# A change to a kernel

A Trainium2 kernel in Tile for eight cores. Each change is traced through the code before it is run; then its result is given, and at the end why.

## The inputs

From the reference program:

~~~python
D_MODEL = 1024
BATCH = 1
SEQ = 1024
DEPTH = 2
CHUNK = 64
Q_BLOCK = 128
RMS_EPS = 1e-6
ROPE_BASE = 10000.0
RET_HEADS = 8
RET_QK_DIM = D_MODEL // RET_HEADS
RET_V_DIM = 2 * RET_QK_DIM
RET_QK_WIDTH = RET_HEADS * RET_QK_DIM
RET_WIDTH = RET_HEADS * RET_V_DIM
RET_IN = 2 * RET_QK_WIDTH + 2 * RET_WIDTH
MLA_HEADS = 8
MLA_NOPE = 128
MLA_ROPE = 64
MLA_V = 128
MLA_WIDTH = MLA_HEADS * MLA_V
Q_LORA = 384
KV_LORA = 256
MLA_IN = Q_LORA + MLA_WIDTH
kernel_name = 'yoco_retention_mla_sandwich'
_drawn_inputs = setup_float32
def setup_float32(seed: int = 0) -> dict:
    key = jax.random.key(0)
    ks = jax.random.split(key, 20)
    n_a = DEPTH // 2
    n_b = DEPTH - n_a
    f32 = jnp.float32
    def w(k, shape, fan_in):
        return jax.random.normal(k, shape, f32) * (fan_in ** -0.5)
    def gain(k, shape):
        return 1.0 + 0.02 * jax.random.normal(k, shape, f32)
    return {
        'x': jax.random.normal(ks[0], (BATCH, SEQ, D_MODEL), f32),
        'g_pre_a': gain(ks[1], (n_a, D_MODEL)),
        'w_in_a': w(ks[2], (n_a, D_MODEL, RET_IN), D_MODEL),
        'gn_gain_a': gain(ks[3], (n_a, RET_WIDTH)),
        'w_out_a': w(ks[4], (n_a, RET_WIDTH, D_MODEL), RET_WIDTH),
        'g_post_a': gain(ks[5], (n_a, D_MODEL)),
        'g_kv': gain(ks[6], (D_MODEL,)),
        'w_kv_a': w(ks[7], (D_MODEL, KV_LORA + MLA_ROPE), D_MODEL),
        'g_kv_lat': gain(ks[8], (KV_LORA,)),
        'w_uk': w(ks[9], (KV_LORA, MLA_HEADS * MLA_NOPE), KV_LORA),
        'w_uv': w(ks[10], (KV_LORA, MLA_WIDTH), KV_LORA),
        'g_pre_b': gain(ks[11], (n_b, D_MODEL)),
        'w_in_b': w(ks[12], (n_b, D_MODEL, MLA_IN), D_MODEL),
        'g_q_lat': gain(ks[13], (n_b, Q_LORA)),
        'w_uq': w(ks[14], (n_b, Q_LORA, MLA_HEADS * (MLA_NOPE + MLA_ROPE)), Q_LORA),
        'w_out_b': w(ks[15], (n_b, MLA_WIDTH, D_MODEL), MLA_WIDTH),
        'g_post_b': gain(ks[16], (n_b, D_MODEL)),
    }
def setup_float32(seed=0):
    import zlib
    import numpy as np
    out = dict(_drawn_inputs(seed))
    spreads = {}
    factors = {'gn_gain_a': 3.107,
     'g_post_a': 2.823,
     'g_kv': 3.754,
     'g_kv_lat': 3.33,
     'g_pre_b': 3.41,
     'g_q_lat': 5.023,
     'g_post_b': 4.973}
    for name, (base, spread) in spreads.items():
        noise = np.random.default_rng([zlib.crc32(name.encode()), seed]).standard_normal(out[name].shape)
        drawn = base * np.exp(spread * noise) if base else spread * noise
        out[name] = __import__('jax').numpy.asarray(drawn.astype(out[name].dtype))
    for name, factor in factors.items():
        out[name] = (out[name] * factor).astype(out[name].dtype)
    return out
def setup_inputs():
    return {k: jnp.asarray(v).astype(jnp.bfloat16) for k, v in setup_float32(0).items()}
~~~

## The kernel

This version passes the check below. Parts that the changes do not touch are left out, as marked.

~~~python
import numpy as np
import ml_dtypes
import concourse.bass as bass
from concourse import mybir
from concourse.kernels.custom_comms.mesh import (
    tile_mesh_alltoall_device,
)
from concourse.libnrt import (
    PhysicalAddress,
    get_dma_mask_from_physical,
    logical_to_physical_core_id,
)
F32 = mybir.dt.float32
BF = mybir.dt.bfloat16
F16 = mybir.dt.float16
ALU = mybir.AluOpType
ACT = mybir.ActivationFunctionType
AX = mybir.AxisListType
GROUPS = [list(range(8))]
EPS = 1e-6
def input_shard_spec():
    return {}
def _tables():
    S, P = 1024, 128
# ... lines 25 to 29 left out
    qs = np.exp(log_g[:, None] * loc[None])[:, :, None]
    ks = np.exp(-log_g[:, None] * loc[None])[:, :, None] * 128.0 ** -0.5
# ... lines 32 to 49 left out
    return percore, scales, rt, cst, ident.astype(np.float16)
def gather0(tc, dsts, srcs):
    def phys(lg, node):
        return logical_to_physical_core_id(lg, node, trn_type="TRN2")
    route = get_dma_mask_from_physical
    with tc.collective(replica_groups=GROUPS, shared_outs=dsts, sems=len(dsts)) as cc:
        for arm in tc.SwitchCoreId([mybir.EngineType.Pool], n=256):
            rank = arm.logical % 8
            node = arm.node_id_4 & 1
            base = arm.logical - rank
            if rank:
                to = phys(base, node)
                pa = PhysicalAddress.from_phys(to)
                for d, s, sem in zip(dsts, srcs, cc.sems):
                    cc.remote_dma(d[:, rank - 1], s, remote_sem=sem, pid=pa.pnc, routing_id=pa.rid,
                                  dma_engine_mask=route(arm.pa.phys, to))
            else:
                cc.wait_entry_barrier(synchronizes=dsts)
                n = sum(bin(route(phys(base + r, node), arm.pa.phys)).count("1") for r in range(1, 8))
                for d, sem in zip(dsts, cc.sems):
                    cc.wait_inc(sem, n, acquire=[d])
def kernel(tc, ins, outs):
    nc = tc.nc
    out = outs[0]
    percore, scales, rt, cst, id16 = _tables()
    NPC = percore.shape[2]
# ... lines 76 to 88 left out
    xo = wp.tile([128, 1024], BF, name="xo")
    xs = [wp.tile([128, 1024], BF, name=f"x{j}", tag=f"x{j}") for j in range(8)]
    cstt = wp.tile([128, 256], BF, name="cstt")
    ident, mask = cstt[:, 0:128], cstt[:, 128:256]
    idh = wp.tile([128, 128], F16, name="idh")
    pc = wp.tile([128, NPC], F32, name="pc")
    psc = wp.tile([128, 8], F32, name="psc")
    rtt = wp.tile([128, 8, 2, 64], F16, name="rtt")
    gpa = wp.tile([128, 8], BF, name="gpa")
    wraw = [wp.tile([128, 4, 768], BF, name=f"wraw{k}", tag=f"wr{k}") for k in range(2)]
    def load_win(a, n):
        rows = wia[a * 128:(a + n) * 128, :].rearrange("(k p) c -> p k c", p=128)
        if n == 1:
            for lo, nb, b0, c in ((256, 3, 1, 256), (0, 6, 0, 128)):
                nc.sync.dma_start(
                    out=wraw[a // 4][:, a % 4, lo:lo + 2 * c].rearrange("p (b c) -> p b c", b=2),
                    in_=rows.rearrange("p k (b c) -> p (k b) c", b=nb)[:, b0:b0 + 2, bass.ds(pid * c, c)])
        else:
            for lo, src, c in ((256, 2048, 256), (512, 4096, 256), (0, 0, 128), (128, 1024, 128)):
                nc.sync.dma_start(out=wraw[a // 4][:, a % 4:a % 4 + n, lo:lo + c], in_=rows[:, :, src:src + 8 * c][:, :, bass.ds(pid * c, c)])
    def load_x(j, eng=nc.sync):
        eng.dma_start(out=xs[j][:], in_=x2[j * 128:(j + 1) * 128, :])
    nc.scalar.dma_start(out=cstt[:], in_=d_cst[:, :])
    load_x(0, nc.scalar)
    load_x(1, nc.scalar)
    g8 = wp.tile([8, 128], BF, name="g8")
# ... lines 115 to 127 left out
    gng = wp.tile([128, 2], BF, name="gng")
    gkv = wp.tile([128, 8], BF, name="gkv")
    gpb = wp.tile([128, 8], BF, name="gpb")
    gql = wp.tile([128, 3], BF, name="gql")
    gkl = wp.tile([128, 2], BF, name="gkl")
    gpoa = wp.tile([128, 1024], BF, name="gpoa")
    gpob = wp.tile([128, 1024], BF, name="gpob")
# ... lines 135 to 139 left out
    wka = wp.tile([128, 8, 320], BF, name="wka")
    nc.sync.dma_start(out=wka[:], in_=ins["w_kv_a"].rearrange("(k p) c -> p k c", p=128))
    wib3 = ins["w_in_b"][0].rearrange("(k p) c -> p k c", p=128)
    wibq = wp.tile([128, 8, 384], BF, name="wibq")
    nc.sync.dma_start(out=wibq[:], in_=wib3[:, :, 0:384])
    wuq = wp.tile([128, 3, 8, 192], BF, name="wuq")
    nc.sync.dma_start(out=wuq[:], in_=ins["w_uq"][0].rearrange("(k p) (h c) -> p k h c", p=128, h=8))
    woa = [xp.tile([128, 4, 1024], BF, name=f"woa{k}") for k in range(4)]
# ... lines 148 to 153 left out
    wibg = wp.tile([128, 8, 1024], BF, name="wibg")
    wuk, wuv, wob = [], [], []
    def late_loads():
        for nm, lst, base in (("w_uk", wuk, 0), ("w_uv", wuv, 1)):
            t = wp.tile([128, 2, 1024], BF, name=nm, tag=f"wr{base}")
            nc.sync.dma_start(out=t[:], in_=ins[nm].rearrange("(a p) c -> p a c", p=128))
            lst.extend([t[:, 0, :], t[:, 1, :]])
    def later_loads(after):
        for a in range(2):
            hold(nc.sync.dma_start(out=wibg[:, 4 * a:4 * a + 4, :], in_=wib3[:, 4 * a:4 * a + 4, 384:1408]), after)
        for h in range(8):
            t = wp.tile([128, 1024], BF, name=f"wob{h}", tag=f"x{h}")
            d = nc.sync.dma_start(out=t[:], in_=ins["w_out_b"][0][h * 128:(h + 1) * 128, :])
            hold(d, after)
            wob.append(t)
        d = nc.sync.dma_start(out=gpob[:], in_=ins["g_post_b"][0:1, :].to_broadcast([128, 1024]))
        hold(d, after)
    def hold(d, after):
        tc.add_manual_dep(d.ins, after.ins.name, mybir.DependencyInfo(mybir.DependencyClass.Sync, mybir.DependencyReason.DATA), reason="load after exchange")
    neghalf = wp.tile([128, 8], F32, name="neghalf")
    nc.gpsimd.memset(neghalf[:], -0.5)
    def rsqrt(o, i):
        return nc.gpsimd.tensor_tensor(out=o, in0=i, in1=neghalf[:, 0:1], op=ALU.pow)
    def rsqrt_of(o, i, c, tag, op=ALU.add):
        m = sp.tile([128, 1], F32, name="m" + tag)
        if op == ALU.add and not isinstance(c, float):
            nc.gpsimd.tensor_tensor(out=m[:], in0=i, in1=c, op=op)
        else:
            nc.gpsimd.tensor_scalar(out=m[:], in0=i, scalar1=c, scalar2=None, op0=op)
        return rsqrt(o, m[:])
    gnf = wp.tile([128, 2], F32, name="gnf")
    r8 = wp.tile([128, 8], F32, name="r8")
    sq8 = wp.tile([128, 8], F32, name="sq8")
    sk8 = wp.tile([128, 8], F32, name="sk8")
    rh8 = wp.tile([128, 8], F32, name="rh8")
    ss8 = wp.tile([128, 8], F32, name="ss8")
    ms8 = wp.tile([128, 8], F32, name="ms8")
    ms4 = wp.tile([128, 8], F32, name="ms4")
    def stats(j0, j1):
        c = slice(j0, j1)
        for j in range(j0, j1):
            junk = ap_.tile([128, 1024], BF, name="junk", bufs=1)
# ... lines 196 to 205 left out
    win = [xp.tile([128, 768], F16, name=f"win{k}") for k in range(8)]
    ysend = wp.tile([128, 8, 256], F16, name="ysend")
    yin = wp.tile([128, 8, 256], F16, name="yin")
    ps_cm = tc.psum_pool(name="ps", bufs=1)
    pp = ps_cm.__enter__()
    BUFS = {"A": 2, "B": 1, "C": 2, "D": 1, "E": 1, "F": 1}
    def bank(shape, dt, name, tag):
        return pp.tile(shape, dt, name=name, tag=tag, bufs=BUFS[tag])
    if True:
        xT, pqk, pvg, ev, Rs = {}, {}, {}, {}, {}
        def transposes(j):
            p = bank([128, 8, 128], BF, "xTp", "C")
            for k in range(8):
                mm = nc.tensor.transpose(p[:, k, :], xs[j][:, k * 128:(k + 1) * 128], ident)
            xT[j] = xp.tile([128, 8, 128], BF, name=f"xT{j % 4}", tag=f"xT{j % 4}")
            (nc.scalar.copy if j >= 5 else nc.vector.tensor_copy)(out=xT[j][:], in_=p[:])
            return mm
        def alloc(j):
            pqk[j] = bank([128, 256], F32, "pqk", "E" if j == 1 else "B")
            pvg[j] = bank([128, 512], F32, "pvg", "A")
        def project(j, k, part):
            if part >= 2:
                c = slice(256 * (part - 2), 256 * (part - 1))
                return nc.tensor.matmul(pvg[j][:, c], lhsT=xT[j][:, k, :], rhs=win[k][:, 256 * (part - 1):256 * part], start=(k == 0), stop=(k == 7))
            if part == 0:
                return nc.tensor.matmul(pqk[j][:], lhsT=xT[j][:, k, :], rhs=win[k][:, 0:256], start=(k == 0), stop=(k == 7))
            else:
                nc.tensor.matmul(pvg[j][:], lhsT=xT[j][:, k, :], rhs=win[k][:, 256:768], start=(k == 0), stop=(k == 7))
        qrs = {}
        def evac(j):
            if j < 2:
                evac_vg(j)
                evac_qk(j)
            else:
                evac_qk(j)
                evac_vg(j)
        def evac_qk(j):
            qk = ap_.tile([128, 2, 2, 64], F16, name="qk")
            nc.scalar.activation(out=qk[:, 0].rearrange("p a b -> p (a b)"), in_=pqk[j][:, 0:128], func=ACT.Copy, scale=sq8[:, j:j + 1])
            nc.scalar.activation(out=qk[:, 1].rearrange("p a b -> p (a b)"), in_=pqk[j][:, 128:256], func=ACT.Copy, scale=sk8[:, j:j + 1])
            evac_rope(j, qk)
        def evac_vg(j):
            v = ap_.tile([128, 256], F16, name="v", bufs=4)
            nc.scalar.activation(out=v[:], in_=pvg[j][:, 0:256], func=ACT.Copy, scale=r8[:, j:j + 1])
            th = ap_.tile([128, 256], F16, name="th")
            nc.scalar.activation(out=th[:], in_=pvg[j][:, 256:512], func=ACT.Tanh, scale=rh8[:, j:j + 1])
            u = ap_.tile([128, 256], F32, name="u", bufs=4)
            nc.vector.scalar_tensor_tensor(out=u[:], in0=th[:], scalar=1.0, in1=pvg[j][:, 256:512], op0=ALU.add, op1=ALU.mult)
            ev[j] = (v, u)
        def evac_rope(j, qk):
            t1 = ap_.tile([128, 2, 2, 64], F16, name="t1")
            t2 = ap_.tile([128, 2, 2, 64], F16, name="t2")
            qr = ap_.tile([128, 2, 2, 64], F16, name="qr", bufs=4)
            cosb = rtt[:, j, 0:1, :].to_broadcast([128, 4, 64])
            sinb = rtt[:, j, 1:2, :].to_broadcast([128, 4, 64])
            f4 = "p a b c -> p (a b) c"
            nc.vector.tensor_tensor(out=t1[:].rearrange(f4), in0=qk[:].rearrange(f4), in1=cosb, op=ALU.mult)
            nc.vector.tensor_tensor(out=t2[:].rearrange(f4), in0=qk[:].rearrange(f4), in1=sinb, op=ALU.mult)
            nc.vector.tensor_tensor(out=qr[:, :, 0], in0=t1[:, :, 0], in1=t2[:, :, 1], op=ALU.subtract)
            nc.vector.tensor_tensor(out=qr[:, :, 1], in0=t1[:, :, 1], in1=t2[:, :, 0], op=ALU.add)
            qrs[j] = qr
        ph = {}
        def phase1(j):
            qr = qrs[j]
            qkTp = bank([128, 2, 128], F16, "qkTp", "C")
            for a in range(2):
                nc.tensor.transpose(qkTp[:, a, :], qr[:, a].rearrange("p a b -> p (a b)"), idh[:])
            qkT = ap_.tile([128, 2, 128], F16, name="qkT")
            (nc.scalar.copy if j >= 5 else nc.vector.tensor_copy)(out=qkT[:], in_=qkTp[:])
            ph[j] = qkT
        def phase1b(j):
            (v, u), qr = ev[j], qrs[j]
            qkT = ph[j]
            sT = bank([128, 128], F32, "sT", "D" if j < 7 else "B")
            mm = nc.tensor.matmul(sT[:], lhsT=qkT[:, 1, :], rhs=qkT[:, 0, :], start=True, stop=True)
            if j < 7:
                R = bank([128, 256], F32, "R", "F")
                if j > 0:
                    nc.tensor.matmul(R[:], lhsT=idh[:], rhs=Rs[j][:], start=True, stop=False)
                nc.tensor.matmul(R[:], lhsT=qr[:, 1].rearrange("p a b -> p (a b)"), rhs=v[:], start=(j == 0), stop=True)
                Rs[j + 1] = ap_.tile([128, 256], F16, name="Rsb")
                nc.scalar.activation(out=Rs[j + 1][:], in_=R[:], func=ACT.Copy, scale=psc[:, 2:3])
            PT = ap_.tile([128, 128], F16, name="PT")
            nc.vector.tensor_tensor(out=PT[:], in0=sT[:], in1=pc[:, 0:128], op=ALU.mult)
            ph[j] = (qkT, PT)
            return mm
        def phase2(j):
            v, u = ev[j]
            qkT, PT = ph[j]
            O = bank([128, 256], F32, "O", "E" if j < 7 else "A")
            if j > 0:
                nc.tensor.matmul(O[:], lhsT=qkT[:, 0, :], rhs=Rs[j][:], start=True, stop=False)
            mm = nc.tensor.matmul(O[:], lhsT=PT[:], rhs=v[:], start=(j == 0), stop=True)
            st = sp.tile([128, 6], F32, name="st")
            nc.vector.bn_stats(out=st[:], in_=O[:])
            mv = sp.tile([128, 2], F32, name="mv")
            nc.vector.bn_aggr(out=mv[:], in_=st[:])
            ve = sp.tile([128, 1], F32, name="ve")
            nc.vector.tensor_scalar(out=ve[:], in0=mv[:, 1:2], scalar1=EPS, scalar2=ms4[:, j:j + 1], op0=ALU.add, op1=ALU.mult)
            rs = sp.tile([128, 1], F32, name="rs")
            pw = rsqrt(rs[:], ve[:])
            def fold(eng, i):
                w_, g_ = ((wka, gkv), (wibq, gpb))[i // 8]
                k = i % 8
                return eng.tensor_scalar(out=w_[:].bitcast(F16)[:, k, :], in0=w_[:, k, :], scalar1=g_[:, k:k + 1], scalar2=None, op0=ALU.mult)
            if 1 <= j < 5:
                for i in range(3):
                    hold(fold(nc.gpsimd, 4 * (j - 1) + i) if j < 4 or i < 2 else fold(nc.vector, 14), pw)
                hold(fold(nc.vector, 4 * (j - 1) + 3), pw)
            z1 = ap_.tile([128, 256], F32, name="z1")
            nc.vector.scalar_tensor_tensor(out=z1[:], in0=O[:], scalar=mv[:, 0:1], in1=u[:], op0=ALU.subtract, op1=ALU.mult)
            ph[j] = (z1, rs)
            return mm
        def phase3(j):
            z1, rs = ph[j]
            z = ap_.tile([128, 256], F16, name="z")
# ... lines 322 to 325 left out
            if 3 <= j < 6:
                for a in range(2):
                    nc.scalar.activation(out=ysend[:, j, a * 128:(a + 1) * 128], in_=yTp[:, a, :], func=ACT.Copy, scale=gnf[:, a:a + 1])
                return mm
            nc.vector.tensor_tensor(out=ysend[:, j, :].rearrange("p (a n) -> p a n", a=2), in0=yTp[:], in1=gng[:].unsqueeze(2).to_broadcast([128, 2, 128]), op=ALU.mult)
            return mm
        wla, wlb = wka[:].bitcast(F16), wibq[:].bitcast(F16)
        aq = xp.tile([128, 384], F32, name="aq")
        ak = xp.tile([128, 320], F32, name="ak")
        sx = sp.tile([128, 1], F32, name="sx")
        xoT = xp.tile([128, 8, 128], BF, name="xoT")
        def x_transposes():
            p = bank([128, 8, 128], BF, "xoTp", "C")
            for k in range(8):
                nc.tensor.transpose(p[:, k, :], xo[:, k * 128:(k + 1) * 128], ident)
            nc.scalar.copy(out=xoT[:], in_=p[:])
            junk = ap_.tile([128, 1024], BF, name="junk", bufs=1)
            nc.scalar.activation(out=junk[:], in_=xo[:], func=ACT.Square, accum_out=sx[:])
        zs = {}
        xmm = [(n, wl, acc, k) for n, wl, acc in ((320, wla, ak), (384, wlb, aq)) for k in range(8)]
        xps = {}
        def x_part(count, after):
            for i in range(count):
                n, wl, acc, k = xmm.pop(0)
                if k == 0:
                    xps[n] = bank([128, n], F32, "pa", "F" if n == 320 else "D")
                mm = nc.tensor.matmul(xps[n][:], lhsT=xoT[:, k, :], rhs=wl[:, k, :], start=(k == 0), stop=(k == 7))
                if i == 0:
                    hold(mm, after)
                xps["last"] = mm
                if k == 7:
                    hold(nc.scalar.copy(out=acc[:], in_=xps[n][:]), zs[7])
        wqr = wp.tile([128, 3, 8, 128], BF, name="wqr")
        warm = wp.tile([128, 512], BF, name="warm")
        nc.vector.memset(warm[:], 0.0)
        pwarm = bank([128, 512], F32, "pwarm", "F")
        def warmers(n, after=None, w=512):
            pwarm = bank([128, 512], F32, "pwarm", "F")
            for i in range(n):
                mm = nc.tensor.matmul(pwarm[:, 0:w], lhsT=warm[:, 0:128], rhs=warm[:, 0:w], start=True, stop=True)
                if i == 0 and after is not None:
                    hold(mm, after)
        warmers(7)
        transposes(0)
# ... lines 370 to 388 left out
        def late(j):
            if j == 3:
                late_loads()
                for a in range(3):
                    nc.vector.tensor_copy(out=wqr[:, a, :, 0:64], in_=wuq[:, a, :, 128:192])
                    nc.vector.tensor_copy(out=wqr[:, a, :, 64:96], in_=wuq[:, a, :, 160:192])
                    nc.vector.tensor_copy(out=wqr[:, a, :, 96:128], in_=wuq[:, a, :, 128:160])
            if j == 2:
                x_transposes()
        def proj(j, part):
            for k in range(8):
                project(j, k, part)
# ... lines 401 to 434 left out
        phase3(6)
        last = phase2(7)
        mm7 = phase3(7)
        x_part(5, last)
        x_part(11, mm7)
        warmers(11, xps["last"], 256)
    tile_mesh_alltoall_device(tc, yin[:], ysend[:], replica_groups=GROUPS)
    gf = wp.tile([128, 5], F32, name="gf")
    nc.vector.tensor_copy(out=gf[:, 0:3], in_=gql[:])
    nc.vector.tensor_copy(out=gf[:, 3:5], in_=gkl[:])
    ones = wp.tile([128, 128], F16, name="ones")
    nc.gpsimd.memset(ones[:], 1.0)
    tT = xp.tile([128, 8, 128], F16, name="tT", tag="xT0")
    h1 = wp.tile([128, 1024], F16, name="h1")
    def quarters(mm, gain, tag, each=None):
        s4 = sp.tile([128, 3, 4], F32, name="s4" + tag)
        t = []
        for qd in range(4):
            c = slice(qd * 256, (qd + 1) * 256)
            py = bank([128, 256], F32, "py", "AABD"[qd])
            mm(py, c)
            tt = ap_.tile([128, 256], F16, name="tt" + tag, bufs=4)
            jk = ap_.tile([128, 512], BF, name="jk")
            def squares():
                nc.scalar.activation(out=jk[:, 0:256], in_=py[:], func=ACT.Square, scale=1.0 / 32, accum_out=s4[:, 0, qd:qd + 1])
            if each is None:
                squares()
            nc.vector.tensor_tensor(out=tt[:], in0=py[:], in1=gain[:, c], op=ALU.mult)
            if each is not None:
                squares()
            t.append(tt)
            if each is not None:
                each(qd, c, tt, s4)
        return t, s4
    def y_scale(ssum, tag):
        r2 = sp.tile([128, 1], F32, name="r" + tag)
        rsqrt_of(r2[:], ssum, EPS, "2" + tag)
        return r2
    def residual(t, r2, res, dst, after=None):
        for qd in range(4):
            c = slice(qd * 256, (qd + 1) * 256)
            i = nc.vector.scalar_tensor_tensor(out=dst[:, c], in0=t[qd][:], scalar=r2[:], in1=res[:, c], op0=ALU.mult, op1=ALU.add)
            if after is not None:
                hold(i, after)
    wgh = wibg[:].bitcast(F16)
    def mm_a(py, c):
        for kt in range(16):
            mm = nc.tensor.matmul(py[:], lhsT=yin[:, kt // 2, (kt % 2) * 128:(kt % 2 + 1) * 128],
                                  rhs=woa[kt // 4][:, kt % 4, c], start=(kt == 0), stop=(kt == 15))
            if not wob:
                later_loads(mm)
    plq = bank([128, 384], F32, "plq", "E")
    plk = bank([128, 320], F32, "plk", "F")
    last_lat = []
    def lat_part(qd, c, tt, s4):
        p = bank([128, 2, 128], F16, "tTp", "C")
        for a in range(2):
            nc.tensor.transpose(p[:, a, :], tt[:, a * 128:(a + 1) * 128], idh[:])
        k2 = slice(2 * qd, 2 * qd + 2)
        nc.vector.tensor_copy(out=tT[:, k2, :], in_=p[:])
        for pl, wl in ((plk, wla), (plq, wlb)):
            for k in (2 * qd, 2 * qd + 1):
                last_lat.append(nc.tensor.matmul(pl[:], lhsT=tT[:, k, :], rhs=wl[:, k, :], start=(k == 0), stop=(k == 7)))
        jk = ap_.tile([128, 512], BF, name="jk")
        nc.scalar.activation(out=jk[:, 0:256], in_=tt[:], func=ACT.Square, scale=(EPS / 1024) ** 0.5, accum_out=s4[:, 1, qd:qd + 1])
        if qd < 2:
            for k in range(4 * qd, 4 * qd + 4):
                nc.vector.tensor_scalar(out=wgh[:, k, :], in0=wibg[:, k, :], scalar1=gpb[:, k:k + 1], scalar2=None, op0=ALU.mult)
        jv = ap_.tile([128, 256], BF, name="jv")
        nc.vector.scalar_tensor_tensor(out=jv[:], in0=tt[:], scalar=2 * EPS / 1024, in1=xo[:, c], op0=ALU.mult, op1=ALU.mult, accum_out=s4[:, 2, qd:qd + 1])
    t, s4 = quarters(mm_a, gpoa, "a", lat_part)
    s1 = sp.tile([128, 3], F32, name="s1a")
    nc.vector.reduce_sum(out=s1[:, 0:1], in_=s4[:, 0, :], axis=AX.X)
    r2 = y_scale(s1[:, 0:1], "a")
    nc.vector.reduce_sum(out=s1[:, 1:3], in_=s4[:, 1:3, :], axis=AX.X)
    sxe = sp.tile([128, 1], F32, name="sxe")
    nc.vector.tensor_scalar(out=sxe[:], in0=sx[:], scalar1=EPS / 1024, scalar2=EPS * EPS, op0=ALU.mult, op1=ALU.add)
    lk = ap_.tile([128, 320], F16, name="lk", bufs=1)
    lq = ap_.tile([128, 384], F16, name="lq", bufs=1)
    nc.vector.scalar_tensor_tensor(out=lk[:], in0=plk[:], scalar=r2[:], in1=ak[:], op0=ALU.mult, op1=ALU.add)
    e1 = sp.tile([128, 1], F32, name="e1")
    nc.gpsimd.tensor_scalar(out=e1[:], in0=s1[:, 1:2], scalar1=r2[:], scalar2=s1[:, 2:3], op0=ALU.mult, op1=ALU.add)
    em = sp.tile([128, 1], F32, name="em")
    nc.gpsimd.tensor_scalar(out=em[:], in0=e1[:], scalar1=r2[:], scalar2=sxe[:], op0=ALU.mult, op1=ALU.add)
    def keep_warm(n, after):
        p = bank([128, 256], F32, "pwarm", "B")
        for i in range(n):
            mm = nc.tensor.matmul(p[:], lhsT=warm[:, 0:128], rhs=warm[:, 0:256], start=True, stop=True)
            if i == 0:
                hold(mm, after)
    lat = wp.tile([128, 6, 128], F16, name="lat")
    def norm_scale(src, n, tag):
        jk = ap_.tile([128, 512], BF, name="jk")
        s2 = sp.tile([128, 1], F32, name="s" + tag)
        nc.scalar.activation(out=jk[:, 0:n], in_=src, func=ACT.Square, scale=n ** -0.5, accum_out=s2[:])
        r = sp.tile([128, 1], F32, name="r" + tag)
        return r, rsqrt_of(r[:], s2[:], em[:], "v" + tag)
    def diag(r, tag, after=None):
        dg = ap_.tile([128, 128], F16, name="dg" + tag, bufs=1)
        i = nc.vector.tensor_scalar(out=dg[:], in0=idh[:], scalar1=r[:], scalar2=None, op0=ALU.mult)
        if after is not None:
            hold(i, after)
        return dg
    def transposed(src, n, a0, g0, tag, dg=None, after=None):
        p = bank([128, n // 128, 128], F16 if dg is None else F32, "p" + tag, "C")
        for a in range(n // 128):
            if dg is None:
                mm = nc.tensor.transpose(p[:, a, :], src[:, a * 128:(a + 1) * 128], idh[:])
            else:
                mm = nc.tensor.matmul(p[:, a, :], lhsT=src[:, a * 128:(a + 1) * 128], rhs=dg[:], start=True, stop=True)
                hold(mm, after)
        if dg is None:
            i = nc.vector.tensor_tensor(out=lat[:, a0:a0 + n // 128, :], in0=p[:], in1=gf[:, g0:g0 + n // 128].unsqueeze(2).to_broadcast([128, n // 128, 128]), op=ALU.mult)
        else:
            for a in range(n // 128):
                i = nc.scalar.activation(out=lat[:, a0 + a, :], in_=p[:, a, :], func=ACT.Copy, scale=gf[:, g0 + a:g0 + a + 1])
        return mm, i
    keep_warm(3, last_lat[-1])
    lq_i = nc.vector.scalar_tensor_tensor(out=lq[:], in0=plq[:], scalar=r2[:], in1=aq[:], op0=ALU.mult, op1=ALU.add)
    mm, ev_k = transposed(lk[:, 0:256], 256, 0, 3, "k")
    hold(ev_k, lq_i)
    rk, pwk = norm_scale(lk[:, 0:256], 256, "k")
    rq, pwq = norm_scale(lq[:], 384, "q")
    kr = ap_.tile([128, 64], F16, name="kr")
    a1 = ap_.tile([128, 64], F32, name="a1")
    a2 = ap_.tile([128, 64], F32, name="a2")
    hold(nc.vector.tensor_tensor(out=a1[:], in0=lk[:, 256:320], in1=pc[:, 128:192], op=ALU.mult), ev_k)
    hold(nc.vector.tensor_tensor(out=a2[:], in0=lk[:, 256:320], in1=pc[:, 192:256], op=ALU.mult), ev_k)
    nc.vector.tensor_tensor(out=kr[:, 0:32], in0=a1[:, 0:32], in1=a2[:, 32:64], op=ALU.subtract)
    nc.vector.tensor_tensor(out=kr[:, 32:64], in0=a1[:, 32:64], in1=a2[:, 0:32], op=ALU.add)
    r1 = sp.tile([128, 1], F32, name="r1")
    hold(rsqrt_of(r1[:], em[:], 1.0 / EPS, "1", ALU.mult), pwq)
    xp_cm.__exit__(None, None, None)
    lp_cm = tc.sbuf_pool(name="lp", bufs=1, reuse_waits="tile")
    lp = lp_cm.__enter__()
    u2 = lp.tile([128, 8, 128], F16, name="u2")
    ks = lp.tile([128, 8, 2, 128], F16, name="ks")
    ki = lp.tile([128, 8, 2, 128], F16, name="ki")
    qsd = lp.tile([128, 8, 2, 128], F16, name="qsd")
    qi = lp.tile([128, 8, 2, 128], F16, name="qi")
    vs = lp.tile([128, 8, 128], F16, name="vs")
    vi = lp.tile([128, 8, 128], F16, name="vi")
    os_ = lp.tile([128, 8, 128], F16, name="os_")
    oi = lp.tile([128, 8, 128], F16, name="oi")
    every = [t.bitcast(BF)[:, 0:1792].rearrange("p (r c) -> p r c", r=7) for t in (
        ks[:].rearrange("p r a n -> p (r a n)"), qsd[:].rearrange("p r a n -> p (r a n)"),
        ki[:].rearrange("p r a n -> p (r a n)"), qi[:].rearrange("p r a n -> p (r a n)"))]
    dgk = diag(rk, "k")
    rbp = bank([128, 128], F32, "rb", "C")
    rb_mm = nc.tensor.matmul(rbp[:], lhsT=ones[:], rhs=dgk[:], start=True, stop=True)
    rbk = ap_.tile([128, 128], F32, name="rbk", bufs=1)
    rb_done = nc.vector.tensor_copy(out=rbk[:], in_=rbp[:])
    dgq = diag(rq, "q")
    pk = []
    for hf in range(2):
        pk.append(bank([128, 4, 128], F32, "pk", "A"))
        for h in range(4):
            for a in range(2):
                mm = nc.tensor.matmul(pk[hf][:, h, :], lhsT=wuk[a][:, (hf * 4 + h) * 128:(hf * 4 + h + 1) * 128], rhs=lat[:, a, :], start=(a == 0), stop=(a == 1))
    def v_part(hf, tag, after):
        pv = bank([128, 4, 128], F32, "pv", tag)
        for a in range(2):
            v_mm = nc.tensor.matmul(pv[:], lhsT=lat[:, a, :], rhs=wuv[a][:, hf * 512:(hf + 1) * 512], start=(a == 0), stop=(a == 1))
            hold(v_mm, after)
        return v_mm, nc.scalar.activation(out=vs[:, hf * 4:hf * 4 + 4, :], in_=pv[:], func=ACT.Copy, scale=rk[:])
    hold(rb_mm, mm)
    lat_mm, ev_lat = transposed(lq[:], 384, 3, 0, "q", dgq, rb_mm)
    mm, ev_v = v_part(0, "B", lat_mm)
    hold(ev_v, ev_lat)
    def k_evac(hf):
        h4 = slice(hf * 4, hf * 4 + 4)
        return nc.vector.tensor_tensor(out=ks[:, h4, 0, :], in0=pk[hf][:], in1=rbk[:].unsqueeze(1).to_broadcast([128, 4, 128]), op=ALU.mult)
    i = k_evac(0)
    dr1 = diag(r1, "1", i)
    krp = bank([128, 128], F32, "krp", "C")
    for a in range(2):
        hold(nc.tensor.matmul(krp[a * 64:(a + 1) * 64, :], lhsT=kr[:], rhs=dr1[:], start=True, stop=True), mm)
    hold(k_evac(1), i)
    nc.scalar.copy(out=lat[:, 2, :], in_=krp[:])
    kv_done = nc.vector.tensor_copy(out=ks[:, :, 1, :], in_=lat[:, 2:3, :].to_broadcast([128, 8, 128]))
    for hf in range(2):
        h4 = slice(hf * 4, hf * 4 + 4)
        for slot, tag, wt in ((1, "EB"[hf], wqr), (0, "FD"[hf], wuq)):
            pq = bank([128, 4, 128], F32, "pq", tag)
            for h in range(4):
                for a in range(3):
                    qm = nc.tensor.matmul(pq[:, h, :], lhsT=wt[:, a, hf * 4 + h, 0:128], rhs=lat[:, 3 + a, :], start=(a == 0), stop=(a == 2))
            if slot:
                nc.vector.tensor_tensor(out=qsd[:, h4, 1, :], in0=pq[:], in1=pc[:, 256:384].unsqueeze(1).to_broadcast([128, 4, 128]), op=ALU.mult)
            else:
                ev_q = nc.scalar.copy(out=qsd[:, h4, 0, :], in_=pq[:])
    v_mm, i = v_part(1, "A", qm)
    hold(i, ev_q)
    pairs = [(b[:].rearrange("p r a n -> p r (a n)"), a[:].rearrange("p r a n -> p r (a n)")) for a, b in ((ks, ki), (qsd, qi))] + [(vi[:], vs[:])]
    with tc.collective(replica_groups=GROUPS, shared_outs=[d for d, _ in pairs], sems=3) as cc:
        incs = [cc.remote_dma_broadcast_einops(d, a, remote_sem=sem, rearrange="R P S F -> S P R F") for (d, a), sem in zip(pairs, cc.sems)]
        for (d, _), sem, inc in zip(pairs, cc.sems, incs):
            cc.wait_inc(sem, inc, acquire=[d])
    dr12 = ap_.tile([128, 128], F16, name="dr12", bufs=1)
    hold(nc.vector.tensor_scalar(out=dr12[:], in0=idh[:], scalar1=r1[:], scalar2=r2[:], op0=ALU.mult, op1=ALU.mult), kv_done)
    hn = wp.tile([128, 8, 128], F16, name="hn")
    for hf in range(2):
        k4 = slice(hf * 4, hf * 4 + 4)
        hnp = bank([128, 4, 128], F32, "hnp", "C")
        for k in range(4):
            kk = hf * 4 + k
            hold(nc.tensor.matmul(hnp[:, k, :], lhsT=xo[:, kk * 128:(kk + 1) * 128], rhs=dr1[:], start=True, stop=False), v_mm)
            hn_mm = nc.tensor.matmul(hnp[:, k, :], lhsT=t[kk // 2][:, (kk % 2) * 128:(kk % 2 + 1) * 128], rhs=dr12[:], start=False, stop=True)
        hn_i = (nc.vector.tensor_copy if hf else nc.scalar.copy)(out=hn[:, k4], in_=hnp[:])
    residual(t, r2, xo, h1, hn_i)
    def gate(h, tag, after):
        pg = bank([128, 128], F32, "pg", tag)
        for k in range(8):
            mm = nc.tensor.matmul(pg[:], lhsT=wgh[:, k, h * 128:(h + 1) * 128], rhs=hn[:, k, :], start=(k == 0), stop=(k == 7))
            if k == 0:
                hold(mm, after)
        th2 = ap_.tile([128, 128], F16, name="th2")
        nc.scalar.activation(out=th2[:], in_=pg[:], func=ACT.Tanh, scale=0.5)
        nc.vector.scalar_tensor_tensor(out=u2[:, h], in0=th2[:], scalar=1.0, in1=pg[:], op0=ALU.add, op1=ALU.mult)
    SC = 192.0 ** -0.5
    negone = wp.tile([128, 1], F32, name="negone")
# ... lines 656 to 658 left out
    def scores(j):
# ... lines 660 to 663 left out
        m2 = sp.tile([128, 2], F32, name="mx2")
        for b in range(0, j + 1, 4):
            e = min(b + 4, j + 1)
            sc = bank([128, 4, 128], F32, "sc", "ABAD"[nb % 4])
            nb += 1
            last = e == j + 1
            nc.tensor.matmul(sc[:, 0:e - b, :], lhsT=qi[:, j, 0, :], rhs=ki[:, b:e, 0, :], start=True, stop=False)
            nc.tensor.matmul(sc[:, 0:e - b, :], lhsT=qi[:, j, 1, :], rhs=ki[:, b:e, 1, :], start=False, stop=not last)
            if last:
                mm = nc.tensor.matmul(sc[:, j - b, :], lhsT=ident, rhs=mask, start=False, stop=True)
            nc.vector.reduce_max(out=m2[:, b // 4:b // 4 + 1], in_=sc[:, 0:e - b, :], axis=AX.XY)
            blocks.append((b, e, sc))
        nm = sp.tile([128, 1], F32, name="nm")
        if len(blocks) == 2:
            nc.vector.tensor_scalar(out=nm[:], in0=m2[:, 0:1], scalar1=m2[:, 1:2], scalar2=-SC, op0=ALU.max, op1=ALU.mult)
        else:
            nc.vector.tensor_scalar(out=nm[:], in0=m2[:, 0:1], scalar1=-SC, scalar2=None, op0=ALU.mult)
        sct[j] = (blocks, nm)
        return mm
    def scores01():
        nonlocal nb
        sc = bank([128, 4, 128], F32, "sc", "ABAD"[nb % 4])
        nb += 1
        m2 = sp.tile([128, 2], F32, name="mx2")
        for j, b in ((0, 0), (1, 1)):
            nc.tensor.matmul(sc[:, b:b + j + 1, :], lhsT=qi[:, j, 0, :], rhs=ki[:, 0:j + 1, 0, :], start=True, stop=False)
            nc.tensor.matmul(sc[:, b:b + j + 1, :], lhsT=qi[:, j, 1, :], rhs=ki[:, 0:j + 1, 1, :], start=False, stop=False)
            mm = nc.tensor.matmul(sc[:, b + j, :], lhsT=ident, rhs=mask, start=False, stop=True)
            nc.vector.reduce_max(out=m2[:, j:j + 1], in_=sc[:, b:b + j + 1, :], axis=AX.XY)
        nm = sp.tile([128, 2], F32, name="nm2")
        nc.vector.tensor_scalar(out=nm[:], in0=m2[:], scalar1=-SC, scalar2=None, op0=ALU.mult)
        sct[0] = (sc, nm)
        return mm
    def softmax01():
        sc, nm = sct[0]
        sm = sp.tile([128, 2], F32, name="sm")
        Pt = ap_.tile([128, 8, 128], F16, name="Pt", bufs=3)
        ri = sp.tile([128, 2], F32, name="ri2")
        for j, b in ((0, 0), (1, 1)):
            nc.scalar.activation(out=Pt[:, b:b + j + 1, :], in_=sc[:, b:b + j + 1, :], func=ACT.Exp, scale=SC, bias=nm[:, j:j + 1], accum_out=sm[:, j:j + 1])
        nc.vector.reciprocal(out=ri[:], in_=sm[:])
        for j, b in ((0, 0), (1, 1)):
            nc.vector.tensor_scalar(out=Pt[:, b:b + j + 1, :], in0=Pt[:, b:b + j + 1, :], scalar1=ri[:, j:j + 1], scalar2=0.5, op0=ALU.mult, op1=ALU.mult)
        ptt[0] = ([(0, 3, sc)], Pt, None)
    def softmax(j):
        if j == 0:
            return softmax01()
        blocks, nm = sct[j]
        sm = sp.tile([128, 2], F32, name="sm")
        Pt = ap_.tile([128, 8, 128], F16, name="Pt", bufs=3)
        for b, e, sc in blocks:
            nc.scalar.activation(out=Pt[:, b:e, :], in_=sc[:, 0:e - b, :], func=ACT.Exp, scale=SC, bias=nm[:], accum_out=sm[:, b // 4:b // 4 + 1])
        ri = sp.tile([128, 1], F32, name="ri")
        if len(blocks) == 2:
            s1 = sp.tile([128, 1], F32, name="s1")
            nc.gpsimd.tensor_tensor(out=s1[:], in0=sm[:, 0:1], in1=sm[:, 1:2], op=ALU.add)
            nc.gpsimd.tensor_tensor(out=ri[:], in0=s1[:], in1=negone[:], op=ALU.pow)
        else:
            nc.vector.reciprocal(out=ri[:], in_=sm[:, 0:1])
        if j < 3:
# ... lines 724 to 726 left out
        dp = ap_.tile([128, 128], F16, name="dp")
        nc.gpsimd.tensor_scalar(out=dp[:], in0=idh[:], scalar1=ri[:], scalar2=0.5, op0=ALU.mult, op1=ALU.mult)
        ptt[j] = (blocks, Pt, dp)
    def transp(j):
        blocks, Pt, dp = ptt[j]
        PTs = ap_.tile([128, 8, 128], F16, name="PTs")
        for b, e, _ in blocks:
            ptp = bank([128, 4, 128], F16, "ptp", "C")
            for i in range(b, e):
                mm = nc.tensor.transpose(ptp[:, i - b, :], Pt[:, i, :], idh[:])
            (nc.scalar.copy if b and j < 7 else nc.vector.tensor_copy)(out=PTs[:, b:e], in_=ptp[:, 0:e - b])
        ptt[j] = (PTs, dp)
        return mm
    def values(j):
# ... lines 741 to 744 left out
        if j == 0:
            for d, b, e in ((0, 0, 1), (1, 1, 3)):
                for i in range(b, e):
                    mm = nc.tensor.matmul(oT[:, d, :], lhsT=vi[:, i - b, :], rhs=PTs[:, i, :], start=(i == b), stop=(i == e - 1))
            nc.scalar.copy(out=os_[:, 0:2, :], in_=oT[:])
            return mm
        if j >= 3:
            nc.tensor.matmul(oT[:, 1, :], lhsT=ones[:], rhs=dp[:], start=True, stop=True)
        for i in range(j + 1):
            mm = nc.tensor.matmul(oT[:, 0, :], lhsT=vi[:, i, :], rhs=PTs[:, i, :], start=(i == 0), stop=(i == j))
        if j >= 3:
            ob = ap_.tile([128, 2, 128], F32, name="ob")
            nc.scalar.copy(out=ob[:], in_=oT[:])
            nc.gpsimd.tensor_tensor(out=os_[:, j, :], in0=ob[:, 0, :], in1=ob[:, 1, :], op=ALU.mult)
        else:
            nc.scalar.copy(out=os_[:, j, :], in_=oT[:, 0, :])
        return mm
    for h in range(2):
        gate(h, "EF"[h], hn_mm)
    order = [0, 3, 7, 6, 5, 4, 2]
    NT = len(order)
# ... lines 766 to 782 left out
    keep_warm(6, last_o)
    tile_mesh_alltoall_device(tc, oi[:], os_[:], replica_groups=GROUPS)
    res = wp.tile([128, 1024], BF, name="res")
    yT = ap_.tile([128, 8, 128], F16, name="yT", bufs=1)
    for hf in range(2):
        h4 = slice(hf * 4, hf * 4 + 4)
        nc.vector.tensor_tensor(out=yT[:, h4], in0=oi[:, h4], in1=u2[:, h4], op=ALU.mult)
    def mm_b(py, c):
        for h in range(8):
            nc.tensor.matmul(py[:], lhsT=yT[:, h, :], rhs=wob[h][:, c], start=(h == 0), stop=(h == 7))
    t, s4 = quarters(mm_b, gpob, "z")
    s1 = sp.tile([128, 1], F32, name="s1z")
    nc.vector.reduce_sum(out=s1[:], in_=s4[:, 0, :], axis=AX.X)
    residual(t, y_scale(s1[:], "z"), h1, res)
    qs = [slice(qd * 256, (qd + 1) * 256) for qd in range(4)]
    gather0(tc, every, [res[:, c] for c in qs])
    for hf in range(2):
        hc = slice(hf * 512, (hf + 1) * 512)
        nc.scalar.dma_start(out=out[0][0:128, hc], in_=res[:, hc])
    for qd, c in enumerate(qs):
        nc.sync.dma_start(out=out[0][128:1024, c].rearrange("(r p) f -> p r f", p=128), in_=every[qd])
    for cm in (ps_cm, lp_cm, sp_cm, ap_cm, wp_cm):
        cm.__exit__(None, None, None)
~~~

## The check

Each version is built for the chip and then run in the instruction-level simulator with its race detector on. The run must end, and the outputs must be finite and agree with the reference within bounds. A version can fail by a data race, a semaphore race, a deadlock, NaN or inf, wrong values, a read of memory that it has not written, or a refusal by the build. The simulator fills memory that was never written with NaN and refuses most reads of bytes that still belong to an earlier tile. Tile gives a tile its slot at its first write; tiles of one tag take their slots in the order in which the code first writes them, while other ready work may be reordered; a deadlock over slots is found when the kernel is built. The race detector takes semaphore waits and drains, with what follows from them, as order. Queue order serves between TensorE's matmuls and transposes, except in the row-tile case below; on another engine it does not order a compute instruction's write after an earlier compute instruction's read, whatever the distance. It also counts as data races, when nothing orders them, two engines on one PSUM bank and 32-partition quadrant, reads included; two matmuls from different row tiles of one tiling mode into one bank and quadrant; and two Pool instructions in which different Q7 cores both read or both write the same 16 partitions, the cores being counted from each operand's start partition. A wait on an engine's compute instruction covers its earlier compute instructions. Most reads of SBUF or PSUM bytes last written under another tensor's name are refused, padding included.

## Change 1, to the kernel above

~~~diff
--- before.py
+++ after.py
@@ -492,7 +492,7 @@
             nc.tensor.transpose(p[:, a, :], tt[:, a * 128:(a + 1) * 128], idh[:])
         k2 = slice(2 * qd, 2 * qd + 2)
         nc.vector.tensor_copy(out=tT[:, k2, :], in_=p[:])
-        for pl, wl in ((plk, wla), (plq, wlb)):
+        for pl, wl in ((plq, wlb), (plk, wla)):
             for k in (2 * qd, 2 * qd + 1):
                 last_lat.append(nc.tensor.matmul(pl[:], lhsT=tT[:, k, :], rhs=wl[:, k, :], start=(k == 0), stop=(k == 7)))
         jk = ap_.tile([128, 512], BF, name="jk")
@@ -511,7 +511,8 @@
     nc.vector.tensor_scalar(out=sxe[:], in0=sx[:], scalar1=EPS / 1024, scalar2=EPS * EPS, op0=ALU.mult, op1=ALU.add)
     lk = ap_.tile([128, 320], F16, name="lk", bufs=1)
     lq = ap_.tile([128, 384], F16, name="lq", bufs=1)
-    nc.vector.scalar_tensor_tensor(out=lk[:], in0=plk[:], scalar=r2[:], in1=ak[:], op0=ALU.mult, op1=ALU.add)
+    lq_i = nc.vector.scalar_tensor_tensor(out=lq[:], in0=plq[:], scalar=r2[:], in1=aq[:], op0=ALU.mult, op1=ALU.add)
+    lk_i = nc.vector.scalar_tensor_tensor(out=lk[:], in0=plk[:], scalar=r2[:], in1=ak[:], op0=ALU.mult, op1=ALU.add)
     e1 = sp.tile([128, 1], F32, name="e1")
     nc.gpsimd.tensor_scalar(out=e1[:], in0=s1[:, 1:2], scalar1=r2[:], scalar2=s1[:, 2:3], op0=ALU.mult, op1=ALU.add)
     em = sp.tile([128, 1], F32, name="em")
@@ -550,11 +551,9 @@
                 i = nc.scalar.activation(out=lat[:, a0 + a, :], in_=p[:, a, :], func=ACT.Copy, scale=gf[:, g0 + a:g0 + a + 1])
         return mm, i
     keep_warm(3, last_lat[-1])
-    lq_i = nc.vector.scalar_tensor_tensor(out=lq[:], in0=plq[:], scalar=r2[:], in1=aq[:], op0=ALU.mult, op1=ALU.add)
+    rq, pwq = norm_scale(lq[:], 384, "q")
     mm, ev_k = transposed(lk[:, 0:256], 256, 0, 3, "k")
-    hold(ev_k, lq_i)
     rk, pwk = norm_scale(lk[:, 0:256], 256, "k")
-    rq, pwq = norm_scale(lq[:], 384, "q")
     kr = ap_.tile([128, 64], F16, name="kr")
     a1 = ap_.tile([128, 64], F32, name="a1")
     a2 = ap_.tile([128, 64], F32, name="a2")
@@ -563,44 +562,42 @@
     nc.vector.tensor_tensor(out=kr[:, 0:32], in0=a1[:, 0:32], in1=a2[:, 32:64], op=ALU.subtract)
     nc.vector.tensor_tensor(out=kr[:, 32:64], in0=a1[:, 32:64], in1=a2[:, 0:32], op=ALU.add)
     r1 = sp.tile([128, 1], F32, name="r1")
-    hold(rsqrt_of(r1[:], em[:], 1.0 / EPS, "1", ALU.mult), pwq)
+    hold(rsqrt_of(r1[:], em[:], 1.0 / EPS, "1", ALU.mult), pwk)
     xp_cm.__exit__(None, None, None)
     lp_cm = tc.sbuf_pool(name="lp", bufs=1, reuse_waits="tile")
     lp = lp_cm.__enter__()
     u2 = lp.tile([128, 8, 128], F16, name="u2")
     ks = lp.tile([128, 8, 2, 128], F16, name="ks")
     ki = lp.tile([128, 8, 2, 128], F16, name="ki")
-    qsd = lp.tile([128, 8, 2, 128], F16, name="qsd")
-    qi = lp.tile([128, 8, 2, 128], F16, name="qi")
+    qs2 = [lp.tile([128, 8, 128], F16, name=f"qs{a}") for a in range(2)]
+    qi = [lp.tile([128, 8, 128], F16, name=f"qi{a}") for a in range(2)]
     vs = lp.tile([128, 8, 128], F16, name="vs")
     vi = lp.tile([128, 8, 128], F16, name="vi")
     os_ = lp.tile([128, 8, 128], F16, name="os_")
     oi = lp.tile([128, 8, 128], F16, name="oi")
-    every = [t.bitcast(BF)[:, 0:1792].rearrange("p (r c) -> p r c", r=7) for t in (
-        ks[:].rearrange("p r a n -> p (r a n)"), qsd[:].rearrange("p r a n -> p (r a n)"),
-        ki[:].rearrange("p r a n -> p (r a n)"), qi[:].rearrange("p r a n -> p (r a n)"))]
+    every = [lp.tile([128, 7, 256], BF, name=f"every{qd}") for qd in range(4)]
+    dgq = diag(rq, "q")
     dgk = diag(rk, "k")
     rbp = bank([128, 128], F32, "rb", "C")
     rb_mm = nc.tensor.matmul(rbp[:], lhsT=ones[:], rhs=dgk[:], start=True, stop=True)
     rbk = ap_.tile([128, 128], F32, name="rbk", bufs=1)
     rb_done = nc.vector.tensor_copy(out=rbk[:], in_=rbp[:])
-    dgq = diag(rq, "q")
     pk = []
     for hf in range(2):
         pk.append(bank([128, 4, 128], F32, "pk", "A"))
         for h in range(4):
             for a in range(2):
                 mm = nc.tensor.matmul(pk[hf][:, h, :], lhsT=wuk[a][:, (hf * 4 + h) * 128:(hf * 4 + h + 1) * 128], rhs=lat[:, a, :], start=(a == 0), stop=(a == 1))
+        if hf == 0:
+            mm, ev_lat = transposed(lq[:], 384, 3, 0, "q", dgq, mm)
+    hold(rb_mm, mm)
+    lat_mm = rb_mm
     def v_part(hf, tag, after):
         pv = bank([128, 4, 128], F32, "pv", tag)
         for a in range(2):
             v_mm = nc.tensor.matmul(pv[:], lhsT=lat[:, a, :], rhs=wuv[a][:, hf * 512:(hf + 1) * 512], start=(a == 0), stop=(a == 1))
             hold(v_mm, after)
         return v_mm, nc.scalar.activation(out=vs[:, hf * 4:hf * 4 + 4, :], in_=pv[:], func=ACT.Copy, scale=rk[:])
-    hold(rb_mm, mm)
-    lat_mm, ev_lat = transposed(lq[:], 384, 3, 0, "q", dgq, rb_mm)
-    mm, ev_v = v_part(0, "B", lat_mm)
-    hold(ev_v, ev_lat)
     def k_evac(hf):
         h4 = slice(hf * 4, hf * 4 + 4)
         return nc.vector.tensor_tensor(out=ks[:, h4, 0, :], in0=pk[hf][:], in1=rbk[:].unsqueeze(1).to_broadcast([128, 4, 128]), op=ALU.mult)
@@ -608,25 +605,25 @@
     dr1 = diag(r1, "1", i)
     krp = bank([128, 128], F32, "krp", "C")
     for a in range(2):
-        hold(nc.tensor.matmul(krp[a * 64:(a + 1) * 64, :], lhsT=kr[:], rhs=dr1[:], start=True, stop=True), mm)
+        hold(nc.tensor.matmul(krp[a * 64:(a + 1) * 64, :], lhsT=kr[:], rhs=dr1[:], start=True, stop=True), rb_mm)
     hold(k_evac(1), i)
     nc.scalar.copy(out=lat[:, 2, :], in_=krp[:])
     kv_done = nc.vector.tensor_copy(out=ks[:, :, 1, :], in_=lat[:, 2:3, :].to_broadcast([128, 8, 128]))
-    for hf in range(2):
-        h4 = slice(hf * 4, hf * 4 + 4)
-        for slot, tag, wt in ((1, "EB"[hf], wqr), (0, "FD"[hf], wuq)):
-            pq = bank([128, 4, 128], F32, "pq", tag)
+    for slot, tags, wt in ((1, "EB", wqr), (0, "FD", wuq)):
+        for hf in range(2):
+            h4 = slice(hf * 4, hf * 4 + 4)
+            pq = bank([128, 4, 128], F32, "pq", tags[hf])
             for h in range(4):
                 for a in range(3):
                     qm = nc.tensor.matmul(pq[:, h, :], lhsT=wt[:, a, hf * 4 + h, 0:128], rhs=lat[:, 3 + a, :], start=(a == 0), stop=(a == 2))
             if slot:
-                nc.vector.tensor_tensor(out=qsd[:, h4, 1, :], in0=pq[:], in1=pc[:, 256:384].unsqueeze(1).to_broadcast([128, 4, 128]), op=ALU.mult)
+                rope_i = nc.vector.tensor_tensor(out=qs2[1][:, h4], in0=pq[:], in1=pc[:, 256:384].unsqueeze(1).to_broadcast([128, 4, 128]), op=ALU.mult)
             else:
-                ev_q = nc.scalar.copy(out=qsd[:, h4, 0, :], in_=pq[:])
+                ev_q = (nc.vector.tensor_copy if hf else nc.scalar.copy)(out=qs2[0][:, h4], in_=pq[:])
+    v_mm, i = v_part(0, "A", qm)
     v_mm, i = v_part(1, "A", qm)
-    hold(i, ev_q)
-    pairs = [(b[:].rearrange("p r a n -> p r (a n)"), a[:].rearrange("p r a n -> p r (a n)")) for a, b in ((ks, ki), (qsd, qi))] + [(vi[:], vs[:])]
-    with tc.collective(replica_groups=GROUPS, shared_outs=[d for d, _ in pairs], sems=3) as cc:
+    pairs = [(ki[:].rearrange("p r a n -> p r (a n)"), ks[:].rearrange("p r a n -> p r (a n)")), (qi[1][:], qs2[1][:]), (qi[0][:], qs2[0][:]), (vi[:], vs[:])]
+    with tc.collective(replica_groups=GROUPS, shared_outs=[d for d, _ in pairs], sems=4) as cc:
         incs = [cc.remote_dma_broadcast_einops(d, a, remote_sem=sem, rearrange="R P S F -> S P R F") for (d, a), sem in zip(pairs, cc.sems)]
         for (d, _), sem, inc in zip(pairs, cc.sems, incs):
             cc.wait_inc(sem, inc, acquire=[d])
@@ -641,7 +638,7 @@
             hold(nc.tensor.matmul(hnp[:, k, :], lhsT=xo[:, kk * 128:(kk + 1) * 128], rhs=dr1[:], start=True, stop=False), v_mm)
             hn_mm = nc.tensor.matmul(hnp[:, k, :], lhsT=t[kk // 2][:, (kk % 2) * 128:(kk % 2 + 1) * 128], rhs=dr12[:], start=False, stop=True)
         hn_i = (nc.vector.tensor_copy if hf else nc.scalar.copy)(out=hn[:, k4], in_=hnp[:])
-    residual(t, r2, xo, h1, hn_i)
+    residual(t, r2, xo, h1, rope_i)
     def gate(h, tag, after):
         pg = bank([128, 128], F32, "pg", tag)
         for k in range(8):
@@ -667,8 +664,8 @@
             sc = bank([128, 4, 128], F32, "sc", "ABAD"[nb % 4])
             nb += 1
             last = e == j + 1
-            nc.tensor.matmul(sc[:, 0:e - b, :], lhsT=qi[:, j, 0, :], rhs=ki[:, b:e, 0, :], start=True, stop=False)
-            nc.tensor.matmul(sc[:, 0:e - b, :], lhsT=qi[:, j, 1, :], rhs=ki[:, b:e, 1, :], start=False, stop=not last)
+            nc.tensor.matmul(sc[:, 0:e - b, :], lhsT=qi[0][:, j, :], rhs=ki[:, b:e, 0, :], start=True, stop=False)
+            nc.tensor.matmul(sc[:, 0:e - b, :], lhsT=qi[1][:, j, :], rhs=ki[:, b:e, 1, :], start=False, stop=not last)
             if last:
                 mm = nc.tensor.matmul(sc[:, j - b, :], lhsT=ident, rhs=mask, start=False, stop=True)
             nc.vector.reduce_max(out=m2[:, b // 4:b // 4 + 1], in_=sc[:, 0:e - b, :], axis=AX.XY)
@@ -686,9 +683,10 @@
         nb += 1
         m2 = sp.tile([128, 2], F32, name="mx2")
         for j, b in ((0, 0), (1, 1)):
-            nc.tensor.matmul(sc[:, b:b + j + 1, :], lhsT=qi[:, j, 0, :], rhs=ki[:, 0:j + 1, 0, :], start=True, stop=False)
-            nc.tensor.matmul(sc[:, b:b + j + 1, :], lhsT=qi[:, j, 1, :], rhs=ki[:, 0:j + 1, 1, :], start=False, stop=False)
+            nc.tensor.matmul(sc[:, b:b + j + 1, :], lhsT=qi[0][:, j, :], rhs=ki[:, 0:j + 1, 0, :], start=True, stop=False)
+            nc.tensor.matmul(sc[:, b:b + j + 1, :], lhsT=qi[1][:, j, :], rhs=ki[:, 0:j + 1, 1, :], start=False, stop=False)
             mm = nc.tensor.matmul(sc[:, b + j, :], lhsT=ident, rhs=mask, start=False, stop=True)
+        for j, b in ((0, 0), (1, 1)):
             nc.vector.reduce_max(out=m2[:, j:j + 1], in_=sc[:, b:b + j + 1, :], axis=AX.XY)
         nm = sp.tile([128, 2], F32, name="nm2")
         nc.vector.tensor_scalar(out=nm[:], in0=m2[:], scalar1=-SC, scalar2=None, op0=ALU.mult)
@@ -795,11 +793,11 @@
     nc.vector.reduce_sum(out=s1[:], in_=s4[:, 0, :], axis=AX.X)
     residual(t, y_scale(s1[:], "z"), h1, res)
     qs = [slice(qd * 256, (qd + 1) * 256) for qd in range(4)]
-    gather0(tc, every, [res[:, c] for c in qs])
+    gather0(tc, [e[:] for e in every], [res[:, c] for c in qs])
     for hf in range(2):
         hc = slice(hf * 512, (hf + 1) * 512)
         nc.scalar.dma_start(out=out[0][0:128, hc], in_=res[:, hc])
     for qd, c in enumerate(qs):
-        nc.sync.dma_start(out=out[0][128:1024, c].rearrange("(r p) f -> p r f", p=128), in_=every[qd])
+        nc.sync.dma_start(out=out[0][128:1024, c].rearrange("(r p) f -> p r f", p=128), in_=every[qd][:])
     for cm in (ps_cm, lp_cm, sp_cm, ap_cm, wp_cm):
         cm.__exit__(None, None, None)
~~~

### Trace

1. Hunks in order.
 - `lat_part`: the `plq` (bank E) and `plk` (bank F) matmul pairs swap.
 - `lq_i` moves ahead of the `lk` write; `lk_i` is a new name.
 - `norm_scale` for q precedes `transposed` for k; `hold(ev_k, lq_i)` goes; `r1` is held on `pwk`.
 - In `lp`, `qsd`/`qi` become pairs `qs2[a]`, `qi[a]` of [128,8,128]; `every` becomes four new tiles [128,7,256] BF in place of views of `ks`, `qsd`, `ki`, `qi`.
 - The q transposition (tag C) moves between the `pk` halves; `rb_mm` is held on the last matmul of `pk[1]`; `v_part(0)` moves to tag A after `qm`.
 - The `pq` loops are exchanged; the last nope evacuation goes to Vector.
 - The collective gets four pairs and four semaphores.
 - `residual` is held on `rope_i`.
 - `scores` and `scores01` index the new `qi`; the `scores01` reductions leave the matmul loop.
 - `gather0` and the output DMAs use the new `every`.

2. Latent projections. For qd=0, k=0,1 now write `plq` with start at k=0, then `plk`; for qd=3, k=6,7, with stop at 7. E and F are separate banks, so neither start clears the other's bits. `last_lat[-1]` becomes the last `plk` matmul. `lq_i` reads `plq`, `r2` and `aq`, all written earlier in the code. `norm_scale(lq[:], ...)` follows that write. `em` is written before its three uses. These dependencies close the hunk.

3. `hold(rsqrt_of(...), pwk)`: `pwk` is the Pool power for k, which reads `lk` and `em`; neither depends on `r1`. No cycle arises there.

4. Can tag C deadlock? It has two slots. First writes in code order are the k transposition, `rbp`, the q transposition, `krp`. The q matmuls are held on the last `pk[0]` matmul and must take their slot after `rbp`; `rb_mm` is held on the last `pk[1]` matmul. So the question is whether `pk[1]` needs the q transposition. It reads `lat[:, a, :]` for a=0,1, written by `ev_k`; `ev_lat` writes slices 3, 4 and 5. Those bytes are disjoint, and `pk[1]` uses A's second slot. Hence `pk[0]`, `pk[1]`, `rb_mm`, q matmuls, `krp` is a possible order, since other ready work may pass the waiting q matmuls. The forward dependency is satisfiable.

5. Tag A afterwards: `pk[0]` and `pk[1]` fill the two slots; `v_part(0)` and `v_part(1)` need the slots freed by `k_evac(0)` and `k_evac(1)`. Those need `rbk`, which comes from `rb_mm`, and no V matmul lies upstream. Tag B goes from `keep_warm` to the second rope `pq`; E and F are freed by `lq_i` and the `lk` write; D was freed by the last quarter. The order of slots holds.

6. Exchanged `pq` loops: slot 1 takes E then B with `wqr`, slot 0 takes F then D with `wuq`. Each [128,4,128] F32 tile is 2048 bytes, one bank. Vector reading PSUM and writing F16 SBUF in `tensor_copy` is legal. `qs2[0]` and `qs2[1]` each get both halves 0:4 and 4:8 before the collective reads them.

7. Collective: `pairs` lists ki/ks, `qi[1]`/`qs2[1]`, `qi[0]`/`qs2[0]`, vi/vs, with `sems=4`. Each new q pair has P=128, S=8, F=128, the shape form of vi/vs. Each `wait_inc` has its own semaphore and acquires its own destination. `scores` uses `qi[0][:, j, :]` beside `ki[:, b:e, 0, :]` and `qi[1]` beside slot 1, so the components still match at j=0, 3 and 7.

8. `scores01`: group j=0 uses columns 0:128, j=1 columns 128:384 of one bank. The second start clears written-bits over the bank, after the first group has issued all its accumulations. The Trainium skill's PSUM page states that only bits, not data, are cleared and that matmuls complete in program order, so column 0's sum survives. Moving the reductions later only removes Tensor and Vector interleaving on that bank. Values are preserved.

9. `residual(t, r2, xo, h1, rope_i)`: it reads `t` and `xo`, also read by the `hn` matmuls, and writes `h1`, read only at the end. These reads against reads in SBUF need no order. It closes.

10. New `lp` size: `u2` 2 KiB, `ks` and `ki` 4 each, `qs2` 4, `qi` 4, and `vs`, `vi`, `os_`, `oi` 8, giving 26 KiB; the four `every` tiles add 4 × 7 × 256 × 2 = 14336 bytes, so 40 KiB. The closed `xp` held `win` 12 KiB and `woa` 32 KiB alone. Space suffices.

11. Who writes `every`? The only writer is `gather0`. For `rank` 1 to 7 the arm runs `cc.remote_dma(d[:, rank - 1], s, ..., pid=pa.pnc, ...)` with `pa` the physical core of `base`, that is, core 0. On core 0 seven slices r=0..6 arrive, and `cc.wait_inc(sem, n, acquire=[d])` sits in the else arm. Core 0's `every[qd]` is thus fully written: 7 × 256 columns.

12. What do cores 1 to 7 have in their own `every`? No core sends to them, and no local memset or compute names `every0` to `every3`. Yet `nc.sync.dma_start(out=out[0][128:1024, c]..., in_=every[qd][:])` stands after the gather, outside `SwitchCoreId` and with no `if rank`. All eight cores execute it. On core 3, for example, it reads 3584 bytes per partition of each `every` tile without a preceding local or arriving write.

13. Is that read closed by the earlier contents? Before the change `every` was a bitcast of `ks`, `qsd`, `ki`, `qi`, which every core fills through evacuation or exchange: 1792 BF is 3584 of each tile's 4096 written bytes. Those writes went with the alias. The new tiles lie in the region of `xp`, whose bytes were last written under names such as `win` or `woa`, or were never written. The check refuses the former and fills the latter with NaN. No line closes it.

14. Ranking: the tag C ordering in step 4 is satisfiable, and the other hunks preserve order and values. The unwritten `every` read on cores 1 to 7 is unconditional, met on any schedule at the output DMA. The forecast is a refused read of bytes not written under that tile's name.

Verdict before the run: it reads memory that it has not written, or goes out of bounds (chance of passing: 5 in 100).

### Result

The version read memory that it had not written, or went out of bounds.

~~~text
concourse.bass_interp.WorkerFailure: Worker process crashed during simulation: 2 (exit code 1), 5 (exit code 1), 6 (exit code 1), 8 (exit code 1)
Worker 2 raised RuntimeError: Attempt to read data for sbuf tensor every0_1231 (id: 272) accessed memory that's potentially conflicting with
- woa3_174 (line 147, id: 37)
(The other workers' errors are in this exception's `raised`, and on stderr.)
~~~

## Trying a fix

Steps 11 to 13 found it: `every0_1231` (id 272) is the fresh `every[0]`, and `woa3_174` (line 147, id 37) is the closed `xp` tile beneath it. Workers 5, 6 and 8 have no printed text. Local writes of all four tiles keep the change's separate buffers.

~~~diff
--- before.py
+++ after.py
@@ -577,4 +577,6 @@
     oi = lp.tile([128, 8, 128], F16, name="oi")
     every = [lp.tile([128, 7, 256], BF, name=f"every{qd}") for qd in range(4)]
+    for e in every:
+        nc.vector.memset(e[:], 0.0)
     dgq = diag(rq, "q")
     dgk = diag(rk, "k")
~~~

Every core now writes all 7 × 256 columns of each `every` tile under its own name, after the last uses of the `xp` tiles below. Space is unchanged. Core 0's arriving slices should follow through the entry barrier, as with the old views. The early Vector memset lies before the `residual` writes that the gather's sends need. The remaining risks are the order of memset, remote write and output read, or another fault in the reordered projections that this refusal hid. Chance of passing: 82 in 100.

The patched version passed the check.

The pass confirms that local writes of all four `every` tiles end the refusal. The repair quiets the check: ranks 1 to 7 still copy meaningless rows, now zeros, and rank 0's memset is redundant (the patched version was not run on a chip). It keeps the change's separate buffers and gives up nothing of it, but adds four Vector writes. A rank test on the output loop would remove the read itself on ranks 1 to 7; no such version was run.

## Why change 1 failed

The rule is the check's own: most reads of bytes last written under another tensor's name are refused, this output DMA's read included. A declared count writes nothing: after the join of the arms the read waits for rank 0's count, to which the join pads the other ranks, although nothing has arrived there. Before the change the views of exchanged buffers supplied written bytes.

On a chip the code implies no damage to rank 0's gathered result; the other ranks' rows are meaningless in every version.

The trace in hindsight. The forecast was right for the real cause. Steps 11 to 13 decided it, and step 13 even named `woa` as a possible earlier owner. Two details are wrong without effect on it. In step 3 the power behind `pwk` reads the sum `m` and `neghalf`, and depends on `lk` and `em` only through `m`. In step 4 `ev_lat` is only the last of three activations, the one that writes slice 5.

Recounted: 14336 bytes for the four tiles, 26 KiB plus 14 KiB, and `xp`'s 12 KiB and 32 KiB all hold; so do 3584 of 4096 bytes and columns 128:384.

The slot order of tag C and the moved `scores01` reductions are settled for the check by the patched version, which keeps both and passes. Steps 9 and 11 to 13 also assume that the left-out lines do not read `h1` or write `every`, and that `lp` reuses the space of `xp`, whose opening is left out. For `every[0]` the message bears the reuse out, and the patched version passes with the same `residual`.

To carry over. When a gather's destination changes from views of buffers that every core fills to new tiles, list which ranks the sends reach and which ranks execute the later read. A wait that is satisfied, or padded at a join, does not write the bytes.
